# A change to a kernel

A Trainium2 kernel in raw Bass. Each change is traced through the code before it is run; then its result is given, and at the end why.

## The inputs

From the reference program:

~~~python
D_MODEL = 1024
BATCH = 1
SEQ = 1024
DEPTH = 1
D_MIX = D_MODEL
RWKV_HEADS = 8
RWKV_HEAD_DIM = 64
D_RWKV = RWKV_HEADS * RWKV_HEAD_DIM
DECAY_RANK = 64
ICLR_RANK = 64
GATE_RANK = 128
D_SHIFT = 3 * D_RWKV + DECAY_RANK + ICLR_RANK + GATE_RANK
S5_GROUP_CH = 16
D_S5 = D_MIX - D_RWKV
S5_GROUPS = D_S5 // S5_GROUP_CH
S5_STATE = 64
D_IN = D_SHIFT + D_S5
N_MEM = 256
XATTN_HEADS = 4
XATTN_HEAD_DIM = D_MODEL // XATTN_HEADS
N_EXPERT_GROUPS = 4
EXPERTS_PER_GROUP = 8
N_EXPERTS = N_EXPERT_GROUPS * EXPERTS_PER_GROUP
EXPERT_TOP_K = 2
D_EXPERT = 512
MOE_BLOCK = 128
RMS_EPS = 1e-6
GN_EPS = 64e-5
L2_EPS = 1e-12
kernel_name = "hybrid_rwkv7_s5_memxattn_hiermoe"
~~~

The reference program's inputs, by name, type and shape:

~~~text
x: float32 [1, 1024, 1024]
mem: float32 [1, 256, 1024]
norm_mix_w: float32 [1, 1024]
w_in: float32 [1, 1024, 2304]
mu_shift: float32 [1, 1792]
w0: float32 [1, 512]
w_decay_up: float32 [1, 64, 512]
a0: float32 [1, 512]
w_iclr_up: float32 [1, 64, 512]
w_gate_up: float32 [1, 128, 512]
k_k: float32 [1, 512]
k_a: float32 [1, 512]
r_k: float32 [1, 8, 64]
ln_x_w: float32 [1, 512]
ln_x_b: float32 [1, 512]
s5_lam_re: float32 [1, 32, 64]
s5_lam_im: float32 [1, 32, 64]
s5_log_dt: float32 [1, 32]
s5_b_re: float32 [1, 32, 64, 16]
s5_b_im: float32 [1, 32, 64, 16]
s5_c_re: float32 [1, 32, 16, 64]
s5_c_im: float32 [1, 32, 16, 64]
s5_d: float32 [1, 32, 16]
w_glu: float32 [1, 512, 512]
b_glu: float32 [1, 512]
w_mix_out: float32 [1, 1024, 1024]
norm_xattn_w: float32 [1, 1024]
norm_mem_w: float32 [1, 1024]
w_q: float32 [1, 1024, 1024]
w_k: float32 [1, 1024, 1024]
w_v: float32 [1, 1024, 1024]
w_o: float32 [1, 1024, 1024]
norm_moe_w: float32 [1, 1024]
w_router_group: float32 [1, 1024, 4]
b_router_group: float32 [1, 4]
w_router_expert: float32 [1, 4, 1024, 8]
b_router_expert: float32 [1, 4, 8]
w_exp_gate: float32 [1, 32, 1024, 512]
w_exp_up: float32 [1, 32, 1024, 512]
w_exp_down: float32 [1, 32, 512, 1024]
norm_final_w: float32 [1024]
~~~

## The kernel

This version passes the check below. Parts that the changes do not touch are left out, as marked.

~~~python
from contextlib import ExitStack
import concourse.bass as bass
import numpy as np
from concourse import mybir
F32 = mybir.dt.float32
I32 = mybir.dt.int32
U32 = mybir.dt.uint32
ALU = mybir.AluOpType
ACT = mybir.ActivationFunctionType
AX_X = mybir.AxisListType.X
ds = bass.ds
P = 128
D = 1024
T = 1024
KT = D // P
TT = T // P
HEADS, HD = 8, 64
J = HEADS * HD // P
CH = 64
NC = T // CH
# ... lines 21 to 41 left out
NROWS = _at
def program(nc, I, out, stop=99):
    ctx = ExitStack()
    with ctx:
        def sb(name, shape, dt=F32):
            return ctx.enter_context(nc.sbuf_tensor(name, shape, dt))
        sems = {}
        def sem(name):
            if name not in sems:
# ... lines 51 to 57 stand in the diff
            "pool_marks": ["consts_a", "consts_b", "reset_a", "reset_b", "bd_zero", "toe_zero", "router_consts"],
        }
        def once(event):
            return next((name, events.index(event) + 1) for name, events in ONCE.items() if event in events)
        def reach(event):
            return sem(once(event)[0]), 1
        def reached(event):
            return sem(once(event)[0]), once(event)[1]
        arena = sb("arena", [P, 50 * 1024])
        def unit(a, n=1):
            return arena[:, a * 1024:(a + n) * 1024]
        ident = sb("ident", [P, P])
# ... lines 70 to 73 left out
        lmask = sb("lmask", [P, 6, HD])
# ... lines 75 to 78 left out
        omka = sb("omka", [P, J])
        rkc = sb("rkc", [P, J, 2])
        small = sb("small", [P, 64])
        banks = [ctx.enter_context(nc.psum_tensor(f"bank{i}", [P, 512], F32)) for i in range(8)]
# ... lines 83 to 90 left out
        AR = unit(26, 8).rearrange("p (j c x) -> p j c x", j=J, c=NC)
        BK = unit(34, 8).rearrange("p (j c x) -> p j c x", j=J, c=NC)
# ... lines 93 to 99 left out
        SHIFTED = [12, 13] + [4 * kind + j for j in range(J) for kind in range(3)]
# ... lines 101 to 107 left out
        avecs = [unit(32 if j < J - 1 else 12) for j in range(J)]
        tmps = [unit(33 if j < J - 1 else 13) for j in range(J)]
        gcol = sb("gcol", [P, NC, J])
        wdi = unit(46)[:, 128:640]
        wgu = unit(42)[:, 0:512]
        resets = [unit(40 if j < J - 1 else 14) for j in range(J)]
        Vt = unit(4, 4).rearrange("p (i c) -> p i c", i=TT)
        Gt = unit(0, 4).rearrange("p (i c) -> p i c", i=TT)
        rks = sb("rks", [P, TT, HEADS])
        Yt = unit(16, 4).rearrange("p (i c) -> p i c", i=TT)
        def half(u, i):
            return unit(u + i // 2)[:, 512 * (i % 2):512 * (i % 2) + 512]
# ... lines 120 to 125 stand in the diff
        PM = [unit(8 + i).rearrange("p (h x) -> p h x", h=HEADS) for i in range(4)]
        TTbd = [jx(half(12, i)) for i in range(4)]
        LTbd = [jx(half(15, i)) for i in range(2)]
        Xbd = [jx(half(22, i)) for i in range(2)]
        TS = [half(23, i).rearrange("p (a j x) -> p a j x", a=2, j=J) for i in range(2)]
# ... lines 131 to 137 stand in the diff
                  (3, 0): (1, 0), (3, 1): (1, 1), (4, 0): (1, 2), (4, 1): (1, 3)}
        def pairs(eng, pair):
            pair(eng, -1, 1, True, False)
            with eng.Fori(0, 3) as i:
                pair(eng, i * 2, 0, True, True)
                pair(eng, i * 2 + 1, 1, True, True)
            pair(eng, 6, 0, True, True)
            pair(eng, 7, 1, False, True)
        gtmp = unit(42, 4)
# ... lines 147 to 257 left out
        def _(pool):
# ... lines 259 to 266 left out
            step(pool.memset(ident[:, :], 0.0))
            keep(ident[:, :], ALU.not_equal, 0, [[-1, P]], 1, 1.0)
# ... lines 269 to 274 left out
            pool.nop().then_inc(*reach("consts_a"))
# ... lines 276 to 280 left out
            step(pool.memset(lmask[:, :, :], 0.0))
            for h in (0, 64):
# ... lines 283 to 286 left out
                for lv in range(6):
                    m = 1 << lv
                    v = lmask[h:h + 64, lv, :].rearrange("p (b x) -> p b x", x=2 * m)
# ... lines 290 to 292 left out
            pool.nop().then_inc(*reach("consts_b"))
            pool.wait_ge(sem("w1_evac"), 8)
            pool.dma_start(d_w1, unit(26, 4)).then_inc(sem("s5_stored"), 16)
            pool.wait_ge(*reached("w2_ready"))
            pool.dma_start(d_w2, w2all).then_inc(sem("s5_stored"), 16)
            pool.wait_ge(*reached("trig_ready"))
            pool.dma_start(d_trig, unit(38, 4)).then_inc(sem("s5_stored"), 16)
            pool.wait_ge(*reached("kk_ready"))
# ... lines 301 to 303 left out
            for event, unit_ in (("reset_a", resets[0]), ("reset_b", resets[J - 1])):
                if event == "reset_a":
                    pool.wait_ge(sem("s5_stored"), 64)
                else:
                    pool.wait_ge(sem("elem_done"), J - 1)
                step(pool.memset(unit_, 1.0))
                step(pool.memset(unit_.rearrange("p (c x) -> p c x", x=CH)[:, :, 0:1], 0.0))
                pool.sem_inc(*reach(event))
# ... lines 312 to 318 stand in the diff
            pool.wait_ge(*reached("states_done"))
            step(pool.memset(Toe, 0.0))
            pool.sem_inc(*reach("toe_zero"))
            pool.wait_ge(sem("x_attn"), 4 + 2 * TT)
            for v, pat, base in ((io32, [[1, NE]], 0), (io4b, [[1, NG]], 8), (io8b, [[1, EPG]], 16), (io128, [[P, NE]], 0),
                                 (ioM, [[P, 7]], P), (ioO, [[1, OVER]], 0)):
                step(pool.iota(v, pat, base=base, channel_multiplier=0, allow_small_or_imprecise_dtypes=True))
            step(pool.iota(tokid, [[P, TT]], base=0, channel_multiplier=1))
            step(pool.memset(zint, 0))
            pool.sem_inc(*reach("router_consts"))
# ... lines 329 to 337 left out
            def gather_block(s, n, ns, lead):
                idx_loaded, xb_loaded = (sem("idx_loaded0"), sem("xb_loaded0")) if s == 0 else (sem("idx_loaded1"), sem("xb_loaded1"))
                pool.wait_ge(sem("xT_ps"), n * 2 + 2 * lead)
                pool.dma_start(idx[s], d_slot[ds(n * P, P), :]).then_inc(idx_loaded, 16)
# ... lines 342 to 362 left out
        def _(sp):
# ... lines 364 to 366 left out
            for name, (a, k) in ROWS.items():
                src = I[name][0]
                if name == "r_k":
                    src = src.rearrange("(j h) c -> j (h c)", j=J)
# ... lines 371 to 381 left out
            sp.dma_start(d_y[NE * P:SLOTS, :].rearrange("(b p) d -> p b d", p=P),
                         zeros.rearrange("p (o d) -> p o d", o=1).to_broadcast((P, OVER, D))).then_inc(sem("y_zeroed"), 16)
            sp.dma_start(wdi[0:64, :], I["w_decay_up"][0]).then_inc(sem("lora_loaded"), 16)
            sp.dma_start(wdi[64:128, :], I["w_iclr_up"][0]).then_inc(sem("lora_loaded"), 16)
            def load_tile(pos, s, column):
                sp.wait_ge(sem("z_done"), pos * 2 + 2)
                sp.dma_start(wring[s], w_in[:, :, ds(column, P)]).then_inc(sem("win_loaded0") if s == 0 else sem("win_loaded1"), 16)
# ... lines 389 to 393 left out
            with sp.Fori(0, J // 2) as jj:
# ... lines 395 to 398 left out
            sp.wait_ge(*reached("bd_zero"))
            sp.wait_ge(sem("tokens_evac"), 2 * TT)
            def stage(p, par):
                for h in range(2):
                    c = p * 2 + h
                    loaded = sem("ops_loaded0") if h == 0 else sem("ops_loaded1")
                    sp.wait_ge(sem("bkt_ps"), c + 1)
                    sp.wait_ge(sem("y_ps"), c + 1)
# ... lines 407 to 412 stand in the diff
                    loaded = sem("uv_loaded0") if h == 0 else sem("uv_loaded1")
                    sp.wait_ge(sem("y_ps"), p * 2 + (h + 3))
                    for v in (UV, V0):
                        sp.dma_start(v[h][64:128, :, :], Vt[64 * h:64 * h + 64, ds(p, 1), :].rearrange("p o (h v) -> p (o h) v", h=HEADS)
                                     ).then_inc(loaded, 16)
            def stage_pair(sp, p, par, prep, state):
                if prep:
                    stage(p + 1, 1 - par)
# ... lines 421 to 428 stand in the diff
            for a in range(TAU):
                sp.dma_start(Xg[GC * a:GC * a + GC, :, :], d_u[:, a, :].rearrange("(g i) c -> i g c", i=GC)).then_inc(sem("xg_loaded"), 16)
            sp.dma_start(w2all, d_w2).then_inc(sem("w2_loaded"), 16)
            sp.wait_ge(sem("Y_ready"), 2 + NC)
            sp.dma_start(unit(42, 4), d_trig).then_inc(sem("trig_loaded"), 16)
            sp.wait_ge(*reached("toe_zero"))
            for a in range(TAU):
                sp.dma_start(Toe[GC * a:GC * a + GC, :, GC * a:P], d_kk.rearrange("p (g x) -> p g x", g=GROUPS)[:, :, 0:P - GC * a]).then_inc(sem("toe_loaded"), 16)
            sp.dma_start(lnwb[:, 0:512], I["ln_x_w"].to_broadcast((P, 512))).then_inc(sem("ln_loaded"), 16)
            sp.dma_start(lnwb[:, 512:1024], I["ln_x_b"].to_broadcast((P, 512))).then_inc(sem("ln_loaded"), 16)
# ... lines 439 to 456 left out
            with sp.Fori(0, TT // 2) as ii:
                for s in range(2):
                    sp.wait_ge(sem("mix_ps"), ii * 4 + (2 * s + 2))
                    sp.dma_start(tokring[s], ymixT[:, :, ds(ii * 256 + s * 128, P)]).then_inc(sem("tok0_loaded") if s == 0 else sem("tok1_loaded"), 16)
# ... lines 461 to 465 left out
            with sp.Fori(0, KT // 2) as mm:
                for s in range(2):
                    sp.wait_ge(sem("k_ps"), mm * 2 + (s + 1))
                    sp.dma_start(wkr[s], wk[:, :, ds(mm * 256 + s * P, P)]).then_inc(sem("wk_loaded0") if s == 0 else sem("wk_loaded1"), 16)
            sp.wait_ge(sem("v_ps"), 4)
            sp.dma_start(wvo, I["w_o"][0].rearrange("(k p) n -> p k n", p=P)).then_inc(sem("wo_loaded"), 16)
            def load_expert(s, e, n, lead):
# ... lines 473 to 475 left out
                sp.dma_start(WG[s], I["w_exp_gate"][0, ds(e, 1)].rearrange("o (p k) n -> p (o k) n", p=P)).then_inc(g, 16)
                if lead:
                    sp.wait_ge(sem("up_ps"), n + lead)
                sp.dma_start(WU[s], I["w_exp_up"][0, ds(e, 1)].rearrange("o (p k) n -> p (o k) n", p=P)).then_inc(u, 16)
                if lead:
                    sp.wait_ge(sem("dn_ps"), n * 2 + 2 * lead)
                sp.dma_start(WD[s], I["w_exp_down"][0, ds(e, 1)].rearrange("o (p k) n -> p (o k) n", p=P)).then_inc(d, 16)
# ... lines 483 to 488 left out
            sp.dma_start(brt[:, 0:NG], I["b_router_group"].to_broadcast((P, NG))).then_inc(sem("router_loaded"), 16)
            sp.dma_start(brt[:, NG:NG + NE], I["b_router_expert"].rearrange("a g e -> a (g e)").to_broadcast((P, NE))).then_inc(sem("router_loaded"), 16)
# ... lines 491 to 500 left out
            with sp.Fori(0, OVER) as o:
                with sp.If(o < n_over):
                    e = sp.value_load(eid_i[0:1, ds(o, 1)], min_val=0, max_val=NE - 1)
# ... lines 504 to 506 left out
            sp.dma_start(wfin, I["norm_final_w"].rearrange("(o d) -> o d", o=1).to_broadcast((P, D))).then_inc(sem("wfin_loaded"), 16)
# ... lines 508 to 512 left out
        def norm_pe(pe, base, tiles):
            with pe.Fori(0, tiles // 2) as i:
                for s in range(2):
                    pe.wait_ge(sem("xs_ready"), i * 2 + (base + s + 1))
                    for q in range(2):
                        pe.wait_ge(sem("hT_ready"), i * 4 + (2 * base + 2 * s + q + 1))
                        for k in range(4):
                            t = pe.transpose(banks[4 + 2 * s + q][:, k * P:(k + 1) * P], xs[s][:, 4 * q + k, :], ident[:, :])
                        t.then_inc(sem("xsT_ps"), 1)
        @block.tensor
        def _(pe):
# ... lines 524 to 526 left out
            pe.transpose(banks[7][:, 0:NROWS], prow[0:NROWS, :], ident[0:NROWS, 0:NROWS]).then_inc(*reach("pcol_ps"))
            norm_pe(pe, 0, TT)
            pe.wait_ge(sem("hT_ready"), 4 + 2 * TT)
            pe.wait_ge(*reached("ldrow_ready"))
            pe.transpose(banks[4][:, 0:16], ldrow, ident[0:16, 0:16]).then_inc(*reach("dt_ps"))
            pe.wait_ge(sem("s5_loaded"), 96)
            for a in range(2):
                for r in range(4):
                    m = pe.transpose(banks[5 + a][0:64, r * P:(r + 1) * P], Craw[a][:, r, :], ident[:, :])
            m.then_inc(*reach("c_ps"))
# ... lines 537 to 548 left out
            pe.wait_ge(*reached("v1_ready"))
            for a in range(2):
                for q4 in range(4):
# ... lines 552 to 554 left out
                    for x in range(4):
                        m = pe.transpose(banks[4 + n % 2][:, x * P:(x + 1) * P], V1[a][:, 4 * q4 + x, :], ident[:, :])
# ... lines 557 to 559 left out
            pe.wait_ge(*reached("w2_ready"))
            for q4 in range(4):
                for h in range(2):
# ... lines 563 to 565 left out
                    for x in range(4):
                        q = 4 * q4 + x
                        o = banks[6 + h][0:16, x * P:(x + 1) * P]
                        r = slice(64 * h, 64 * h + 64)
# ... lines 570 to 575 left out
            for j in range(J):
# ... lines 577 to 597 left out
            for i in range(TT):
# ... lines 599 to 601 left out
                for j in range(J):
                    pe.transpose(banks[b][:, j * P:(j + 1) * P], PT[:, 8 + j, i * P:(i + 1) * P], ident[:, :])
                pe.matmul(banks[b + 1][:, :], PT[:, 13, i * P:(i + 1) * P], wgu[:, :], start=True, stop=True).then_inc(sem("tok_ps"), 1)
            pe.wait_ge(sem("elem_done"), J)
            pe.wait_ge(*reached("rkc_ready"))
            pe.wait_ge(sem("kk_norm"), 2 * J)
            for i in range(TT):
                for j in range(J):
                    m = pe.matmul(banks[4][:, 8 * i + 2 * j:8 * i + 2 * j + 2], PT[:, j, i * P:(i + 1) * P], rkc[:, j, :], start=True, stop=True)
            m.then_inc(*reach("rks_ps"))
            pe.wait_ge(sem("tokens_evac"), 2 * TT)
# ... lines 613 to 618 stand in the diff
                c, q = p * 2 + h, 2 * par + h
# ... lines 620 to 668 stand in the diff
                if prep:
                    for h in range(2):
                        prepare_pe(n, np_, h, not state)
                for lv in range(1, 6):
                    for gap in range(2):
                        for h in range(2 if prep else 0):
                            if gap == 0:
                                pe.wait_ge(sem("TS_ready"), n * 12 + (2 * lv - 1 + h))
                                for j in range(J):
                                    m = pe.matmul(LB[h][:, j * 64:j * 64 + 64], LTbd[h][:, j, :], TS[h][:, 0, j, :], start=True, stop=True)
# ... lines 679 to 685 stand in the diff
                                    m = pe.matmul(banks[3 + h][:, 256 + j * 64:256 + j * 64 + 64], Xbd[h][:, j, :], TS[h][:, 1, j, :], start=True, stop=True)
                                m.then_inc(sem("D_ps"), 1)
                        if state and (lv, gap) in PIECES:
                            state_pe(p, par, *PIECES[lv, gap])
            pairs(pe, pair_pe)
            pe.wait_ge(sem("xg_loaded"), 16 * TAU)
            pe.wait_ge(sem("w1_loaded"), 16)
            for q4 in range(4):
                for a in range(2):
# ... lines 695 to 707 left out
            for q4 in range(4):
                for h in range(2):
# ... lines 710 to 712 left out
                    for x in range(4):
                        q = 4 * q4 + x
                        o = banks[n % 4][:, x * P:(x + 1) * P]
                        r = slice(64 * h, 64 * h + 64)
# ... lines 717 to 733 left out
            for i in range(TT):
                if i >= 2:
                    pe.wait_ge(sem("ymix_rwkv"), i - 1)
                for j in range(J):
                    m = pe.transpose(banks[4 + i % 2][:, j * P:(j + 1) * P], Yt[:, i, j * P:(j + 1) * P], ident[:, :])
# ... lines 739 to 774 left out
            def queries(t):
                for m in range(KT):
                    if m % 4 == 0:
                        pe.wait_ge(sem("qr_ready"), t * 2 + (m // 4 + 1))
                    for k in range(KT):
                        mm = pe.matmul(banks[m // 4][:, (m % 4) * P:(m % 4 + 1) * P], wq[:, k, m * P:(m + 1) * P], hB[:, k, ds(t * P, P)],
# ... lines 781 to 783 left out
            def attend(t, s, last):
# ... lines 785 to 795 left out
                for i in range(2):
                    for h in range(XH):
                        m = pe.transpose(banks[4 + i][:, h * P:(h + 1) * P], pr_[:, h, i * P:(i + 1) * P], ident[:, :])
# ... lines 799 to 826 left out
            m.then_inc(*reach("logits_ps"))
            pe.wait_ge(*reached("marks_ready"))
            pe.wait_ge(*reached("consts_b"))
            pe.matmul(banks[1][:, 0:256], strictU[:, :], MS.rearrange("p i e -> p (i e)"), start=True, stop=False)
            pe.matmul(banks[1][:, 0:256], ones[:, :], MA.rearrange("p i e -> p (i e)"), start=False, stop=True)
            pe.matmul(banks[1][:, 256:288], ones[:, :], c32[0], start=True, stop=True).then_inc(*reach("ranks_ps"))
# ... lines 833 to 836 left out
            def tokens_pe(s, n, ns):
                pe.wait_ge(sem("xb_loaded0") if s == 0 else sem("xb_loaded1"), ns * 16 + 16)
                for q in range(2):
                    pe.wait_ge(sem("xbT_ready"), n * 2 + (q + 1))
                    for k in range(4):
                        m = pe.transpose(banks[q][:, k * P:(k + 1) * P], xb[s][:, 4 * q + k:D:KT], ident[:, :])
# ... lines 843 to 856 left out
            def hidden_pe(n):
                pe.wait_ge(sem("hid_ready"), n + 2)
                pe.wait_ge(sem("hidT_ready"), n + 1)
                for k in range(4):
                    m = pe.transpose(banks[4][:, k * P:(k + 1) * P], hid[:, k:FE:4], ident[:, :])
# ... lines 862 to 892 left out
        def norm_act(act, src, junk, base, tiles, use, stored=False, halves=None):
            with act.Fori(0, tiles) as i:
                if halves is not None:
                    act.wait_ge(halves, i * 2 + 6)
                act.activation(junk, src[:, ds(i, 1), :].rearrange("p o d -> p (o d)"), ACT.Square, accum_out=ss[:, ds(i, 1)]).then_inc(sem("ss_ready"), 1)
# ... lines 898 to 901 left out
            with act.Fori(0, tiles // 2) as i:
                for s in range(2):
# ... lines 904 to 906 left out
                    act.activation(xs[s], src[:, ds(i * 2 + s, 1), :].rearrange("p o (k d) -> p (o k) d", k=KT),
                                   ACT.Copy, scale=rstd[:, ds(i * 2 + s, 1)]).then_inc(sem("xs_ready"), 1)
        @block.scalar
        def _(act):
            act.wait_ge(*reached("pcol_ps"))
            act.activation(pcol[:, :], banks[7][:, 0:NROWS], ACT.Copy).then_inc(*reach("pcol_ready"))
# ... lines 913 to 916 left out
            act.activation(a5["dt"], banks[4][:, 0:16], ACT.Exp).then_inc(*reach("s5_dt"))
            act.wait_ge(*reached("s5_angle"))
# ... lines 919 to 921 left out
            act.activation(a5["cs"], a5["ra"], ACT.Sin).then_inc(*reach("s5_trig"))
            act.wait_ge(*reached("c_ps"))
            act.wait_ge(sem("s5_loaded"), 96)
            for a in range(2):
                for h in range(2):
                    for r in range(4):
                        act.activation(Cst[a][64 * h:64 * h + 64, 4 * r:4 * r + 4, :],
                                       banks[5 + a][0:64, r * P:(r + 1) * P].rearrange("n (q h o) -> n h q o", h=2, o=GC)[:, h, :, :],
                                       ACT.Copy).then_inc(sem("c_evac"), 1)
            act.sem_inc(sem("z_evac"), 4)
            def u_act(j):
                for h in range(2):
                    act.wait_ge(sem("z_done"), 4 + 2 * j + h + 1)
                    act.activation(uT[:, j, :].rearrange("p (a c) -> p a c", a=TAU)[:, :, 64 * h:64 * h + 64],
                                   banks[2 * (j % 2) + h][:, :].rearrange("p (c a) -> p a c", a=TAU), ACT.Copy).then_inc(sem("z_evac"), 1)
            def tile_act(pos):
                s = pos % 2
                act.wait_ge(sem("pt_ready"), pos - 4 + 1)
                for h in range(2):
                    act.wait_ge(sem("z_done"), 4 + 2 * pos + h + 1)
                    act.activation(zbuf[s][:, 1 + 512 * h:513 + 512 * h], banks[2 * s + h][:, :], ACT.Copy).then_inc(sem("z_evac"), 1)
            for j in range(4):
                u_act(j)
            for n in range(8):
                act.wait_ge(sem("w1_ps"), n + 1)
                act.activation(W1[n // 4][:, 4 * (n % 4):4 * (n % 4) + 4, :].rearrange("p q x -> p (q x)"), banks[4 + n % 2][:, :], ACT.Copy).then_inc(sem("w1_evac"), 1)
            tile_act(4)
            tile_act(5)
            for n in range(8):
                act.wait_ge(sem("kk_ps"), n + 1)
                q4, h = n // 2, n % 2
                act.activation(KK[:, 8 * q4 + h:8 * q4 + 8:2, :], banks[6 + h][0:16, :].rearrange("p (q x) -> p q x", q=4), ACT.Copy).then_inc(sem("kk_evac"), 1)
# ... lines 954 to 958 left out
            act.activation(small[:, 63:64], small[:, 8:9], ACT.Copy).then_inc(*reach("dwda_ready"))
            for j in range(J):
# ... lines 961 to 983 left out
                for h in range(2):
                    act.activation(tmp[:, 512 * h:512 * h + 512], banks[4 + h][:, :], ACT.Sqrt).then_inc(sem("kk_norm"), 1)
            for i in range(TT):
                b = 2 * (i % 2)
                act.wait_ge(sem("tok_ps"), i + 1)
                act.activation(Vt[:, i, :], banks[b][:, :], ACT.Copy).then_inc(sem("tokens_evac"), 1)
                act.activation(Gt[:, i, :], banks[b + 1][:, :], ACT.Copy).then_inc(sem("tokens_evac"), 1)
            act.wait_ge(*reached("rks_ps"))
# ... lines 992 to 997 stand in the diff
                a.then_inc(event, 1)
            def pair_act(act, p, par, prep, state):
                n, np_ = p + 1, 1 - par
                for h in range(2 if prep else 0):
                    q, c = 2 * np_ + h, n * 2 + h
                    act.wait_ge(sem("PM_ready"), c * 2 + 4)
                    diag(LTbd[h], lambda a: PM[q][0:64, a:HEADS:2, 0:64], sem("LTbd_ready"))
                    act.wait_ge(sem("bkt_ps"), c + 3)
                    act.activation(BKT[q].rearrange("p j x -> p (j x)"), banks[3 + h][:, :], ACT.Copy)
                    act.wait_ge(sem("TS_new"), n * 12 + (h + 1))
                    diag(TTbd[q], lambda a: TS[h][64 * a:64 * a + 64, 1, :, :], sem("TS_ready"))
                for lv in range(1, 6):
                    for gap in range(2):
                        for h in range(2 if prep else 0):
                            if gap == 0:
                                act.wait_ge(sem("Xst_ready"), n * 10 + (2 * lv - 1 + h))
                                diag(Xbd[h], lambda a: Xst[h][64 * a:64 * a + 64, :, :], sem("Xbd_ready"))
                            else:
                                act.wait_ge(sem("TS_new"), n * 12 + (2 * lv + 1 + h))
                                diag(TTbd[2 * np_ + h], lambda a: TS[h][64 * a:64 * a + 64, 1, :, :], sem("TS_ready"))
                        if state and (lv, gap) in PIECES:
                            h, piece = PIECES[lv, gap]
                            c = p * 2 + h
# ... lines 1021 to 1031 stand in the diff
                act.activation(E5[n % 2][:, 512 * (n // 2):512 * (n // 2) + 512], banks[n % 4][:, :], ACT.Copy).then_inc(sem("e_evac"), 1)
            for n in range(8):
                act.wait_ge(sem("y5_ps"), n + 1)
                q4, h = n // 2, n % 2
                act.activation(y5.rearrange("p (g c) -> p g c", g=GROUPS)[:, 8 * q4 + h:8 * q4 + 8:2, :],
                               banks[n % 4][:, :].rearrange("p (q c) -> p q c", q=4), ACT.Gelu_apprx_tanh).then_inc(sem("gelu_done"), 1)
                if n == 3:
                    act.wait_ge(*reached("gn_centred"))
                    act.activation(gtmp, unit(16, 4), ACT.Square).then_inc(*reach("gn_sq"))
            act.wait_ge(*reached("gn_var"))
            act.activation(gstat[:, 1, :], gstat[:, 1, :], ACT.Sqrt).then_inc(*reach("gn_std"))
# ... lines 1043 to 1047 left out
            for i in range(TT):
                act.wait_ge(sem("ymixT_ps"), i + 1)
                act.activation(ymixT[:, 0:4, i * P:(i + 1) * P], banks[4 + i % 2][:, :].rearrange("p (k t) -> p k t", k=4), ACT.Copy).then_inc(sem("ymix_rwkv"), 1)
# ... lines 1051 to 1055 left out
            with act.Fori(0, KT // 2) as mm:
                for s in range(2):
                    act.wait_ge(sem("k_ps"), mm * 2 + (s + 3))
                    act.activation(kT[:, ds(mm * 2 + s, 1), :].rearrange("p o m -> p (o m)"), banks[s][:, 0:MEM], ACT.Copy).then_inc(sem("kT_ready"), 1)
            def queries_act(t, s):
                for h in range(2):
                    act.wait_ge(sem("q_ps"), t * 2 + (h + 1))
                    act.activation(qr[s][:, 4 * h:4 * h + 4, :].rearrange("p k t -> p (k t)"), banks[h][:, :], ACT.Copy).then_inc(sem("qr_ready"), 1)
            def attend_act(t, s, last):
# ... lines 1065 to 1071 left out
                for i in range(2):
                    act.activation(pT[:, i, :, :].rearrange("p h t -> p (h t)"), banks[4 + i][:, :], ACT.Copy).then_inc(sem("pT_ready"), 1)
                act.wait_ge(sem("o_ps"), t + 1)
                for h in range(2):
                    act.activation(oR[s][:, 4 * h:4 * h + 4, :].rearrange("p k t -> p (k t)"), banks[6 + h][:, :], ACT.Copy).then_inc(sem("o_ready"), 1)
# ... lines 1077 to 1085 left out
            act.activation(e8[0][:, :, 0:NG], e8[0][:, :, 0:NG], ACT.Exp).then_inc(*reach("exp_l1"))
            act.wait_ge(*reached("dv_ready"))
            act.activation(s8[6], s8[6], ACT.Exp).then_inc(*reach("exp_dv"))
# ... lines 1089 to 1098 left out
            def hidden_act(n):
                act.wait_ge(sem("hidT_ps"), n + 2)
                act.wait_ge(sem("dn_ps"), n * 2 + 4)
                act.activation(hidT.rearrange("p k t -> p (k t)"), banks[4][:, :], ACT.Copy).then_inc(sem("hidT_ready"), 1)
            def down_act(s, n, ns):
# ... lines 1104 to 1106 left out
                act.activation(ysb[s][:, 0:512], banks[5][:, :], ACT.Copy).then_inc(sem("y_evac0"), 1)
                act.wait_ge(sem("y_evac0"), n + 2)
                act.wait_ge(sem("y_evac1"), n + 2)
                act.dma_start(d_y[ds(n * P, P), :], ysb[s]).then_inc(stored, 16)
# ... lines 1111 to 1124 left out
            with act.Fori(0, TT) as i:
                act.wait_ge(sem("y_added"), i * 2 + 2)
                act.activation(unit(16), Xr[:, ds(i, 1), :].rearrange("p o d -> p (o d)"), ACT.Square, accum_out=ss[:, ds(i, 1)]).then_inc(sem("ss_ready"), 1)
# ... lines 1128 to 1130 left out
        def norm_dve(dve, wname, dst, base, tiles, use):
# ... lines 1132 to 1136 left out
            with dve.Fori(0, tiles // 2) as i:
                for s in range(2):
                    for q in range(2):
# ... lines 1140 to 1142 left out
                        dve.tensor_tensor(dst[:, 4 * q:4 * q + 4, ds(i * 256 + s * 128, P)],
                                          banks[4 + 2 * s + q][:, :].rearrange("p (k t) -> p k t", k=4),
                                          gain[:, 4 * q:4 * q + 4, :].to_broadcast((P, 4, P)), ALU.mult).then_inc(sem("hT_ready"), 1)
        @block.vector
        def _(dve):
# ... lines 1148 to 1169 left out
            m.then_inc(*reach("rkc_ready"))
            dve.wait_ge(sem("s5_loaded"), 96)
            dve.tensor_copy(ldrow.rearrange("p (h n) -> p h n", h=2), ldt.rearrange("p (h o) -> p h o", o=1).to_broadcast((16, 2, NS))).then_inc(*reach("ldrow_ready"))
# ... lines 1173 to 1191 left out
            dve.tensor_scalar(A["ra"], A["ra"], float(np.pi / 2), None, ALU.add).then_inc(*reach("s5_angle"))
# ... lines 1193 to 1214 left out
            q_ = lambda v, n: v.rearrange("p (q o) -> p q o", o=1).to_broadcast((P, PAIRS, n))
# ... lines 1216 to 1225 left out
            def kq(v, k0, n, rev=False):
                return v[:, k0:k0 + n, :].rearrange("p k (q o) -> p q k o", o=1).to_broadcast((P, PAIRS, n, GC))
            def qx(v, n):
                return v.rearrange("p q (o x) -> p q o x", o=1).to_broadcast((P, PAIRS, n, GC))
            w4 = lambda v: v.rearrange("p q (k x) -> p q k x", x=GC)
            sc = s5_tmp[:, 0:2304].rearrange("p (q k x) -> p q k x", q=PAIRS, k=9)
            for a in range(2):
# ... lines 1233 to 1237 left out
                else:
                    dve.scalar_tensor_tensor(W2[1].rearrange("p q x -> p (q x)"), W2[1].rearrange("p q x -> p (q x)"), -1.0,
                                             sc.rearrange("p q k x -> p (q k x)"), ALU.mult, ALU.subtract).then_inc(*reach("w2_ready"))
# ... lines 1241 to 1252 left out
            m.then_inc(*reach("v1_ready"))
# ... lines 1254 to 1263 left out
            while n < SC:
                b = [v.rearrange("p (q o) -> p q o", o=1).to_broadcast((P, PAIRS, n)) for v in (A[p1[0]], A[p1[1]])]
# ... lines 1266 to 1270 left out
            dve.sem_inc(*reach("trig_ready"))
            dve.wait_ge(sem("kk_evac"), 8)
            d3 = s5_tmp[0:16, 0:512].rearrange("p (g x) -> p g x", g=GROUPS)
            tt(d3, ident[0:16, 0:16].rearrange("p (o x) -> p o x", o=1).to_broadcast((16, GROUPS, GC)),
               s5d.rearrange("p (g o) -> p g o", o=1).to_broadcast((16, GROUPS, GC)), ALU.mult)
            dve.tensor_tensor(KK[:, :, 0:GC], KK[:, :, 0:GC], d3, ALU.add).then_inc(*reach("kk_ready"))
# ... lines 1277 to 1284 left out
            dve.wait_ge(*reached("consts_b"))
# ... lines 1286 to 1290 left out
            for j in range(J):
# ... lines 1292 to 1298 left out
                dve.wait_ge(*reached("reset_a" if j < J - 1 else "reset_b"))
# ... lines 1300 to 1313 left out
                dve.wait_ge(sem("gexp_ready"), 3 * j + 3)
                dve.drain()
                dve.scalar_tensor_tensor(AR[:, j, :, 0:64], ch(kk), -1.0, ch(gprev), ALU.mult, ALU.mult)
                dve.tensor_tensor(AR[:, j, :, 64:128], ch(r), ch(gexp), ALU.mult)
                dve.tensor_tensor(avec, avec, kk, ALU.mult)
                dve.tensor_tensor(BK[:, j, :, 64:128], ch(k), ch(ginv), ALU.mult)
                dve.drain()
                dve.tensor_tensor(BK[:, j, :, 0:64], ch(avec), ch(ginv), ALU.mult)
# ... lines 1322 to 1329 stand in the diff
            def prepare_dve(n, par, h, first):
                c, q = n * 2 + h, 2 * par + h
                dve.wait_ge(sem("y_ps"), c + 1)
                for x in range(2):
                    dve.wait_ge(sem("pm_ps"), c * 2 + (x + 1))
                    dve.tensor_tensor(PM[q][:, 4 * x:4 * x + 4, :], banks[x][:, :].rearrange("p (h x) -> p h x", h=4),
                                      heads(pmask[:, :], 4), ALU.mult).then_inc(sem("PM_ready"), 1)
# ... lines 1337 to 1343 stand in the diff
                dve.drain()
                v = TS[h].rearrange("p a j x -> p (a j) x")
                dve.tensor_tensor(v, v, heads(eye[:, :], 2 * J), ALU.add).then_inc(sem("TS_new"), 1)
            def pair_dve(dve, p, par, prep, state):
                n, np_ = p + 1, 1 - par
                if prep:
                    for h in range(2):
                        prepare_dve(n, np_, h, not state)
                for lv in range(1, 6):
                    for gap in range(2):
                        if gap == 1:
                            dve.drain()
                        for h in range(2 if prep else 0):
                            if gap == 0:
                                dve.wait_ge(sem("X_ps"), n * 10 + (2 * lv - 1 + h))
# ... lines 1359 to 1384 stand in the diff
            dve.wait_ge(sem("xg_loaded"), 16 * TAU)
            dve.tensor_copy(Rtab.rearrange("p (q c) -> p q c", q=PAIRS), q_(A["r8"], SC))
            dve.drain()
            dve.memset(Rtab.rearrange("p (q c) -> p q c", q=PAIRS)[:, :, 0:1], 0.0)
            dve.wait_ge(sem("e_evac"), 8)
            dve.wait_ge(sem("trig_loaded"), 16)
            z4 = [zst[0], zst[1], rot[0], rot[1]]
            cmul((E5[0], E5[1]), (trig[0], trig[1]), (E5[0], E5[1]), z4, conj=True)
# ... lines 1393 to 1397 left out
            for o, c in enumerate((ALU.subtract, ALU.add)):
# ... lines 1399 to 1403 left out
                if o == 1:
                    m.then_inc(*reach("sprev_ready"))
# ... lines 1406 to 1408 left out
            bc = lambda v: v.rearrange("p (g o) -> p g o", o=1).to_broadcast((P, TT * HEADS, HD))
            dve.wait_ge(sem("Y_ready"), 2 + NC)
# ... lines 1411 to 1413 left out
            dve.tensor_tensor(Y3, Y3, bc(gstat[:, 0, :]), ALU.subtract).then_inc(*reach("gn_centred"))
# ... lines 1415 to 1420 left out
            dve.tensor_scalar(gstat[:, 1, :], gstat[:, 1, :], 1.0 / HD, 64e-5, ALU.mult, ALU.add).then_inc(*reach("gn_var"))
# ... lines 1422 to 1425 left out
            ln = lambda a: lnwb[:, 512 * a:512 * a + 512].rearrange("p (o c) -> p o c", o=1).to_broadcast((P, TT, 512))
# ... lines 1427 to 1430 left out
            dve.tensor_tensor(Yt, Yt, Gt, ALU.mult).then_inc(*reach("gn_done"))
# ... lines 1432 to 1442 left out
            with dve.Fori(0, TT // 2) as ii:
                for s in range(2):
                    for h in range(2):
                        dve.wait_ge(sem("mix_ps"), ii * 4 + (4 + 2 * s + h + 1))
                        v = Xr[:, ds(ii * 2 + s, 1), 512 * h:512 * h + 512].rearrange("p o d -> p (o d)")
# ... lines 1448 to 1457 left out
            def attend_dve(t, s):
# ... lines 1459 to 1466 left out
                dve.tensor_tensor(pr_, pr_, ssum[s].rearrange("p (h o) -> p h o", o=1).to_broadcast((P, XH, MEM)), ALU.mult).then_inc(sem("p_ready"), 1)
                for h in range(2):
                    dve.wait_ge(sem("oproj_ps"), t * 2 + (h + 1))
                    v = Xr[:, ds(t, 1), 512 * h:512 * h + 512].rearrange("p o d -> p (o d)")
# ... lines 1471 to 1479 left out
            b3 = lambda v, n: v.rearrange("p (o e) -> p o e", o=1).to_broadcast((P, TT, n))
            c3 = lambda v, n: v.rearrange("p (i o) -> p i o", o=1).to_broadcast((P, TT, n))
# ... lines 1482 to 1495 left out
            dve.tensor_tensor(e8[0][:, :, 0:NG], l1, c3(m1, NG), ALU.subtract).then_inc(*reach("l1_ready"))
            tt(e8[1][:, :, 0:NG], b3(io32[:, 0:NG], NG), c3(grp, NG), ALU.is_equal)
            tt(l2.rearrange("p i (g e) -> p i g e", g=NG), LG[:, :, NG:36].rearrange("p i (g e) -> p i g e", g=NG),
               e8[1][:, :, 0:NG].rearrange("p i (g o) -> p i g o", o=1).to_broadcast((P, TT, NG, EPG)), ALU.mult)
# ... lines 1500 to 1505 left out
            dve.tensor_tensor(s8[6], v1, v0, ALU.subtract).then_inc(*reach("dv_ready"))
# ... lines 1507 to 1523 left out
            dve.tensor_tensor(c32[0], MA[:, TT - 1, :], MS[:, TT - 1, :], ALU.add).then_inc(*reach("marks_ready"))
            dve.wait_ge(*reached("ranks_ps"))
            tt(cmpb, banks[1][:, 256:288].rearrange("p (e o) -> p e o", o=1).to_broadcast((P, NE, 7)),
               ioM.rearrange("p (o m) -> p o m", o=1).to_broadcast((P, NE, 7)), ALU.is_gt)
# ... lines 1528 to 1542 left out
            tt(cmpo, c32[2].rearrange("p (o e) -> p o e", o=1).to_broadcast((P, OVER, NE)),
               ioO.rearrange("p (b o) -> p b o", o=1).to_broadcast((P, OVER, NE)), ALU.is_le)
# ... lines 1545 to 1549 left out
            dve.tensor_copy(eid_i[:, 0:1], eid_i[:, 0:1]).then_inc(*reach("slots_ready"))
# ... lines 1551 to 1555 left out
            def tokens_dve(s, n, lead):
                dve.wait_ge(sem("up_ps"), n + lead)
                for q in range(2):
                    dve.wait_ge(sem("xT_ps"), n * 2 + (4 + q + 1))
                    dve.tensor_tensor(xbT[s][:, 4 * q:4 * q + 4, :], banks[q][:, :].rearrange("p (k t) -> p k t", k=4),
                                      gp[:, 4 * q:4 * q + 4, :].to_broadcast((P, 4, P)), ALU.mult).then_inc(sem("xbT_ready"), 1)
# ... lines 1562 to 1612 left out
~~~

## The check

Each version is built for the chip and then run in the instruction-level simulator with its race detector on. The run must end, and the outputs must be finite and agree with the reference within bounds. A version can fail by a data race, a semaphore race, a deadlock, NaN or inf, wrong values, a read of memory that it has not written, or a refusal by the build. The simulator fills memory that was never written with NaN and refuses most reads of bytes that still belong to an earlier tile. The race detector takes semaphore waits and drains, with what follows from them, as order. Queue order serves between TensorE's matmuls and transposes, except in the row-tile case below; on another engine it does not order a compute instruction's write after an earlier compute instruction's read, whatever the distance. It also counts as data races, when nothing orders them, two engines on one PSUM bank and 32-partition quadrant, reads included; two matmuls from different row tiles of one tiling mode into one bank and quadrant; and two Pool instructions in which different Q7 cores both read or both write the same 16 partitions, the cores being counted from each operand's start partition. A wait on an engine's compute instruction covers its earlier compute instructions. Most reads of SBUF or PSUM bytes last written under another tensor's name are refused, padding included.

## Change 1, to the kernel above

~~~diff
--- before.py
+++ after.py
@@ -51,7 +51,7 @@
                 sems[name] = ctx.enter_context(nc.semaphore(name))
             return sems[name]
         ONCE = {
-            "dve_marks": ["rkc_ready", "ldrow_ready", "s5_angle", "w2_ready", "v1_ready", "trig_ready", "kk_ready", "states_done",
+            "dve_marks": ["rkc_ready", "ldrow_ready", "s5_angle", "w2_ready", "v1_ready", "trig_ready", "kk_ready", "bd_zero2", "states_done",
                           "sprev_ready", "gn_centred", "gn_var", "gn_done", "l1_ready", "dv_ready", "marks_ready", "slots_ready"],
             "act_marks": ["pcol_ready", "s5_dt", "s5_trig", "dwda_ready", "rks_ready", "gn_sq", "gn_std", "exp_l1", "exp_dv"],
             "pe_marks": ["pcol_ps", "dt_ps", "c_ps", "rks_ps", "logits_ps", "ranks_ps"],
@@ -120,6 +120,7 @@
         jx = lambda v: v.rearrange("p (j x) -> p j x", j=J)
         ARc = [jx(half(42, i)) for i in range(4)]
         BKz = [unit(44 + s).rearrange("p (h x) -> p h x", h=HEADS) for s in range(2)]
+        BKc = [jx(half(20, i)) for i in range(2)]
         BKT = [jx(half(46, i)) for i in range(4)]
         UV = [half(48, i).rearrange("p (h v) -> p h v", h=HEADS) for i in range(2)]
         V0 = [half(49, i).rearrange("p (h v) -> p h v", h=HEADS) for i in range(2)]
@@ -131,7 +132,6 @@
         Xst = [jx(unit(24)[:, 256 * i:256 * i + 256]) for i in range(2)]
         Qst = jx(unit(24)[:, 512:768])
         Zbd = jx(unit(14)[:, 0:512])
-        Zst = jx(unit(14)[:, 512:768])
         Ztmp = jx(unit(14)[:, 768:1024])
         LB = [banks[2], banks[6]]
         PIECES = {(1, 0): (0, 0), (1, 1): (0, 1), (2, 0): (0, 2), (2, 1): (0, 3),
@@ -312,7 +312,7 @@
             pool.wait_ge(sem("pt_ready"), 2 + 14)
             step(pool.memset(unit(44, 2), 0.0))
             pool.wait_ge(sem("elem_done"), J)
-            for v in (unit(12, 2), unit(14)[:, 0:768], unit(15), unit(22), unit(49)[0:64, :]):
+            for v in (unit(14)[:, 0:512], unit(49)[0:64, :]):
                 step(pool.memset(v, 0.0))
             pool.sem_inc(*reach("bd_zero"))
             pool.wait_ge(sem("Y_ready"), 2 + NC)
@@ -407,6 +407,7 @@
                     for q in range(2):
                         sp.dma_start(BKz[h][64 * q:64 * q + 64, q:HEADS:2, :],
                                      BK[64 * q:64 * q + 64, :, ds(c, 1), :].rearrange("p j o x -> p j (o x)")).then_inc(loaded, 16)
+                    sp.dma_start(BKc[h], BK[:, :, ds(c, 1), :].rearrange("p j o x -> p j (o x)")).then_inc(loaded, 16)
                     sp.dma_start(ARc[2 * par + h], AR[:, :, ds(c, 1), :].rearrange("p j o x -> p j (o x)")).then_inc(loaded, 16)
             def stage_values(p):
                 for h in range(2):
@@ -421,8 +422,8 @@
                 if state:
                     stage_values(p)
             pairs(sp, stage_pair)
-            sp.wait_ge(sem("ops_loaded0"), 48 * (NC // 2))
-            sp.wait_ge(sem("ops_loaded1"), 48 * (NC // 2))
+            sp.wait_ge(sem("ops_loaded0"), 64 * (NC // 2))
+            sp.wait_ge(sem("ops_loaded1"), 64 * (NC // 2))
             sp.wait_ge(sem("s5_stored"), 64)
             sp.wait_ge(sem("u_stored"), 16)
             sp.dma_start(unit(26, 4), d_w1).then_inc(sem("w1_loaded"), 16)
@@ -613,6 +614,7 @@
             pe.wait_ge(*reached("rks_ready"))
             pe.wait_ge(*reached("consts_b"))
             pe.wait_ge(*reached("bd_zero"))
+            pe.wait_ge(*reached("bd_zero2"))
             pe.sem_inc(sem("bkt_ps"), 2)
             pe.sem_inc(sem("y_ps"), 4)
             def state_pe(p, par, h, piece):
@@ -620,49 +622,47 @@
                 if piece == 0:
                     pe.wait_ge(sem("Z_ready"), c + 1)
                     pe.wait_ge(sem("uv_loaded0") if h == 0 else sem("uv_loaded1"), p * 32 + 32)
-                    for x in range(HEADS):
-                        o = banks[5][64 * (x % 2):64 * (x % 2) + 64, (x // 2) * 64:(x // 2) * 64 + 64]
-                        pe.matmul(o, ARc[q][:, x // 2, 0:64], Zbd[:, x // 2, 64 * (x % 2):64 * (x % 2) + 64], start=True, stop=False)
-                        m = pe.matmul(o, PM[q][:, x, 0:64], V0[h][:, x, :], start=False, stop=True)
-                    m.then_inc(sem("Q_ps"), 1)
                     pe.wait_ge(sem("Y_ready"), c + 1)
                     for j in range(J):
-                        pe.matmul(banks[7][64 * h:64 * h + 64, j * P:(j + 1) * P], ARc[q][:, j, 64:128], Zbd[:, j, :],
-                                  start=(j == 0), stop=False, skip_group_check=True)
+                        pe.matmul(banks[7][:, j * P:(j + 1) * P], ARc[q][:, j, :], Zbd[:, j, :], start=(j == 0), stop=False, skip_group_check=True)
+                    for x in range(HEADS):
+                        m = pe.matmul(banks[7][0:64, x * 64:x * 64 + 64], PM[q][:, x, 0:64], V0[h][:, x, :], start=False, stop=(x == HEADS - 1),
+                                      skip_group_check=True)
+                    m.then_inc(sem("Q_ps"), 1)
                 elif piece == 1:
                     pe.wait_ge(sem("Q_ready"), c + 1)
                     pe.wait_ge(sem("TS_ready"), p * 12 + (11 + h))
                     for j in range(J):
-                        m = pe.matmul(banks[5][:, 256 + j * 64:256 + j * 64 + 64], TTbd[q][:, j, :], Qst[:, j, :], start=True, stop=True)
+                        m = pe.matmul(banks[5][:, j * 64:j * 64 + 64], TTbd[q][:, j, :], Qst[:, j, :], start=True, stop=True)
                     m.then_inc(sem("U_ps"), 1)
                 elif piece == 2:
                     pe.wait_ge(sem("U_ready"), c * 2 + 2)
-                    for x in range(HEADS):
-                        o = banks[5][64 * (x % 2):64 * (x % 2) + 64, (x // 2) * 64:(x // 2) * 64 + 64]
-                        m = pe.matmul(o, BKT[q][:, x // 2, 64 * (x % 2):64 * (x % 2) + 64], UV[h][:, x, :], start=True, stop=True)
+                    for j in range(J):
+                        m = pe.matmul(banks[5][:, j * P:(j + 1) * P], BKT[q][:, j, :], UV[h][:, 2 * j:2 * j + 2, :].rearrange("p h v -> p (h v)"),
+                                      start=True, stop=True)
                     m.then_inc(sem("M_ps"), 1)
                 else:
                     for x in range(HEADS):
-                        m = pe.matmul(banks[7][64 * h:64 * h + 64, x * 64:x * 64 + 64], PM[q][:, x, 64:128], UV[h][:, x, :],
+                        m = pe.matmul(banks[7][64:128, x * 64:x * 64 + 64], PM[q][:, x, 64:128], UV[h][:, x, :],
                                       start=False, stop=(x == HEADS - 1), skip_group_check=True)
                     m.then_inc(sem("y_ps"), 1)
             def prepare_pe(n, par, h, first):
                 c, q = n * 2 + h, 2 * par + h
-                pe.wait_ge(sem("ops_loaded0") if h == 0 else sem("ops_loaded1"), n * 48 + 48)
+                pe.wait_ge(sem("ops_loaded0") if h == 0 else sem("ops_loaded1"), n * 64 + 64)
                 for x in range(HEADS):
                     if x % 4 == 0:
                         pe.wait_ge(sem("PM_ready"), c * 2 + (x // 4 + 1))
                     m = pe.matmul(banks[x // 4][:, (x % 4) * P:(x % 4 + 1) * P], BKz[h][:, x, :], ARc[q][:, x // 2, :], start=True, stop=True)
                     if x % 4 == 3:
                         m.then_inc(sem("pm_ps"), 1)
-                for x in range(HEADS):
-                    o = LB[h][64 * (x % 2):64 * (x % 2) + 64, (x // 2) * 64:(x // 2) * 64 + 64]
-                    m = pe.matmul(o, ARc[q][:, x // 2, 0:64], BKz[h][:, x, 0:64], start=True, stop=True)
+                for j in range(J):
+                    m = pe.matmul(LB[h][0:64, j * P:(j + 1) * P].rearrange("p (x s) -> p x s", x=2), ARc[q][:, j, 0:64],
+                                  BKz[h][:, 2 * j:2 * j + 2, 0:64], start=True, stop=True)
                 m.then_inc(sem("L_ps"), 1)
                 if not first:
                     pe.wait_ge(sem("TS_ready"), n * 12 + (h - 1))
-                for x in range(HEADS):
-                    m = pe.matmul(banks[3 + h][:, x * 64:x * 64 + 64], BKz[h][:, x, :], ident[:, 64 * (x % 2):64 * (x % 2) + 64], start=True, stop=True)
+                for j in range(J):
+                    m = pe.transpose(banks[3 + h][:, j * P:(j + 1) * P], BKc[h][:, j, :], ident[:, :])
                 m.then_inc(sem("bkt_ps"), 1)
             def pair_pe(pe, p, par, prep, state):
                 n, np_ = p + 1, 1 - par
@@ -679,7 +679,7 @@
                                 m.then_inc(sem("X_ps"), 1)
                             else:
                                 pe.wait_ge(sem("Xst_ready"), n * 10 + (2 * lv - 1 + h))
-                                for j in range(J):
+                                for j in range(J if lv < 5 else 0):
                                     pe.matmul(banks[3 + h][:, j * 64:j * 64 + 64], TTbd[2 * np_ + h][:, j, :], Xst[h][:, j, :], start=True, stop=True)
                                 pe.wait_ge(sem("Xbd_ready"), n * 10 + (2 * lv - 1 + h))
                                 for j in range(J):
@@ -992,6 +992,7 @@
             act.activation(rks.rearrange("p i h -> p (i h)"), banks[4][:, 0:64], ACT.Copy).then_inc(*reach("rks_ready"))
             act.sem_inc(sem("Y_ready"), 2)
             act.wait_ge(*reached("bd_zero"))
+            act.wait_ge(*reached("bd_zero2"))
             def diag(dst, src, event=None):
                 for q in range(2):
                     a = act.activation(dst[64 * q:64 * q + 64, :, 64 * q:64 * q + 64], src(q), ACT.Copy)
@@ -1021,11 +1022,11 @@
                             if piece == 1:
                                 act.wait_ge(sem("U_ps"), c + 1)
                                 for q in range(2):
-                                    act.activation(UV[h][0:64, q:HEADS:2, :], jx(banks[5][64 * q:64 * q + 64, 256:512]), ACT.Copy).then_inc(sem("U_ready"), 1)
+                                    act.activation(UV[h][0:64, q:HEADS:2, :], jx(banks[5][64 * q:64 * q + 64, 0:256]), ACT.Copy).then_inc(sem("U_ready"), 1)
                             elif piece == 3:
                                 act.wait_ge(sem("y_ps"), c + 5)
                                 act.activation(Yt[64 * h:64 * h + 64, ds(p, 1), :].rearrange("p o c -> p (o c)"),
-                                               banks[7][64 * h:64 * h + 64, :], ACT.Copy).then_inc(sem("Y_ready"), 1)
+                                               banks[7][64:128, :], ACT.Copy).then_inc(sem("Y_ready"), 1)
             pairs(act, pair_act)
             for n in range(8):
                 act.wait_ge(sem("e_ps"), n + 1)
@@ -1322,8 +1323,11 @@
                 dve.tensor_tensor(r, r, k, ALU.mult)
                 dve.tensor_copy(gcol[:, :, j:j + 1], ch(gexp)[:, :, 63:64]).then_inc(sem("elem_done"), 1)
                 dve.drain()
+            for v in (unit(12, 2), unit(15), unit(22)):
+                m = dve.memset(v, 0.0)
+            m.then_inc(*reach("bd_zero2"))
             dve.wait_ge(*reached("bd_zero"))
-            dve.wait_ge(*reached("consts_b"))
+            dve.drain()
             dve.sem_inc(sem("Z_ready"), 1)
             heads = lambda m, n: m.rearrange("p (o x) -> p o x", o=1).to_broadcast((m.shape[0], n, m.shape[1]))
             dve.sem_inc(sem("PM_ready"), 2)
@@ -1337,7 +1341,8 @@
                 if not first:
                     dve.wait_ge(sem("TS_ready"), n * 12 + (h - 1))
                 dve.wait_ge(sem("L_ps"), c + 1)
-                dve.tensor_tensor(TS[h][:, 0, :, :], jx(LB[h][:, 0:256]), heads(lmask[:, 0, :], J), ALU.mult)
+                for x in range(2):
+                    dve.tensor_tensor(TS[h][64 * x:64 * x + 64, 0, :, :], jx(LB[h][0:64, :])[:, :, 64 * x:64 * x + 64], heads(lmask[0:64, 0, :], J), ALU.mult)
                 dve.drain()
                 for x in range(2):
                     dve.tensor_tensor(TS[h][64 * x:64 * x + 64, 1, :, :], PM[q][0:64, x:HEADS:2, 0:64], heads(lmask1T[0:64, :], J), ALU.mult)
@@ -1359,26 +1364,28 @@
                                 dve.tensor_tensor(Xst[h], jx(LB[h][:, 0:256]), heads(lmask[:, lv, :], J), ALU.mult).then_inc(sem("Xst_ready"), 1)
                             else:
                                 dve.wait_ge(sem("D_ps"), n * 10 + (2 * lv - 1 + h))
-                                v = TS[h].rearrange("p a j x -> p (a j x)")
-                                dve.tensor_tensor(v, v, banks[3 + h][:, :], ALU.add).then_inc(sem("TS_new"), 1)
+                                a = 0 if lv < 5 else 256
+                                v = TS[h].rearrange("p a j x -> p (a j x)")[:, a:512]
+                                dve.tensor_tensor(v, v, banks[3 + h][:, a:512], ALU.add).then_inc(sem("TS_new"), 1)
                         if state and (lv, gap) in PIECES:
                             h, piece = PIECES[lv, gap]
                             c = p * 2 + h
                             if piece == 0:
                                 dve.wait_ge(sem("Q_ps"), c + 1)
-                                dve.tensor_copy(Qst.rearrange("p j x -> p (j x)"), banks[5][:, 0:256]).then_inc(sem("Q_ready"), 1)
+                                for x in range(2):
+                                    m = dve.tensor_copy(Qst[64 * x:64 * x + 64, :, :], jx(banks[7][0:64, :])[:, :, 64 * x:64 * x + 64])
+                                m.then_inc(sem("Q_ready"), 1)
                             elif piece == 2:
                                 dve.drain()
                                 dve.wait_ge(sem("M_ps"), c + 1)
-                                dve.tensor_tensor(Ztmp, Zst, jx(banks[5][:, 0:256]), ALU.add)
+                                diagonal = [(slice(64 * x, 64 * x + 64), slice(64 * x, 64 * x + 64)) for x in range(2)]
+                                for r, x in diagonal:
+                                    dve.tensor_tensor(Ztmp[r, :, :], Zbd[r, :, x], jx(banks[5][r, :])[:, :, x], ALU.add)
                                 dve.drain()
-                                gc = gcol[:, ds(c, 1), :].rearrange("p o j -> p (o j)").rearrange("p (j o) -> p j o", o=1)
-                                for x in range(2):
-                                    r = slice(64 * x, 64 * x + 64)
-                                    gx = gcol[64 * x:64 * x + 64, ds(c, 1), :].rearrange("p o j -> p (o j)").rearrange("p (j o) -> p j o", o=1)
-                                    m = dve.tensor_tensor(Zbd[r, :, 64 * x:64 * x + 64], Ztmp[r, :, :], gx.to_broadcast((64, J, 64)), ALU.mult)
+                                for r, x in diagonal:
+                                    g = gcol[r, ds(c, 1), :].rearrange("p o j -> p (o j)").rearrange("p (j o) -> p j o", o=1)
+                                    m = dve.tensor_tensor(Zbd[r, :, x], Ztmp[r, :, :], g.to_broadcast((64, J, 64)), ALU.mult)
                                 m.then_inc(sem("Z_ready"), 1)
-                                dve.tensor_tensor(Zst, Ztmp, gc.to_broadcast((P, J, 64)), ALU.mult)
                 dve.drain()
             pairs(dve, pair_dve)
             dve.sem_inc(*reach("states_done"))
~~~

### Trace

1. The hunks, in order.
 - ONCE: adds `bd_zero2` to `dve_marks`, after `kk_ready`.
 - `BKc = half(20, i)`: a new view of unit 20.
 - `Zst` goes; Pool's zeroing shrinks to unit 14 columns 0:512 and unit 49.
 - SP: a fourth DMA per chunk, with totals of 64 per pair.
 - PE: waits on `bd_zero2`. Piece 0 puts Q and Y in bank 7, all 128 partitions. U moves to bank 5 columns 0:256 and M to all of bank 5. Piece 3 always writes bank 7 partitions 64:128.
 - PE prepare: L in `LB[h][0:64]` by four matmuls; BKT by `pe.transpose` of `BKc`. At lv 5 the first-half matmuls are skipped.
 - ACT: waits on `bd_zero2`, reads U at 0:256, and reads Y from `banks[7][64:128, :]`.
 - DVE: memsets units 12, 13, 15, 22; L masking by halves; TS update by half at lv 5; Q from bank 7; the Z update reads `Zbd`.

2. Mark numbering. `once` gives `events.index(event) + 1`, so `bd_zero2` is value 8 and `states_done` 9. DVE reaches `kk_ready` before its element loop, `bd_zero2` after it and `states_done` last. All are DVE increments in list order, so the counts hold.

3. Does anything still use units 12, 13, 15, 22 when DVE zeroes them? Pool did this after `elem_done` J, which DVE itself raises last in its loop, followed by `dve.drain()`. Pool's `s5_stored` 64 wait precedes `pool.sem_inc(*reach("reset_a"))`, and DVE waits for `reset_a`. DVE therefore knows the printed orders Pool had. The layout of some earlier users is in left-out lines. `m.then_inc` on the third memset covers the first two, and PE and ACT wait for it.

4. The removed DVE wait on `consts_b`: an earlier `dve.wait_ge(*reached("consts_b"))` stands before the `for j in range(J)` loop, so nothing is lost.

5. `BKc`. Half 0 and half 1 are both in unit 20; Yt takes 16 to 19 and Xbd 22, so the printed views do not meet it. SP writes after `bd_zero` and `tokens_evac`. Restaging waits `bkt_ps >= c + 1`; with a start of 2, chunk c-2's transpose raises it to c+1, and that chunk used the same h. Four DMAs of 16 make 64 per pair: `n * 64 + 64` and the final `64 * (NC // 2)` agree.

6. L and BKT shapes. The L output is 64 partitions by [2, 64] at columns j*128, with matching moving data `BKz[h][:, 2j:2j+2, 0:64]`. DVE reads columns 64x of each j into partitions 64x, so heads 2j+x land as before. The transpose gives columns (j, 64x + key), the same as the old x*64 layout. The M matmul then has heads' products on diagonal blocks, which are what DVE reads. Shapes are sound.

7. Z update without `Zst`. The drain opening piece 2 orders the earlier `Zbd` and `Ztmp` accesses; a second drain separates the `Zbd` read from its write. PE's reads of `Zbd` in piece 0 precede the `M_ps` increment DVE waits for. No hazard here.

8. Bank 5. U is written after `Q_ready`; M overwrites U after `U_ready >= c*2+2`, which is ACT's second read. The next U write comes after piece 0's `Z_ready` wait, which covers DVE's read of M. Ordered.

9. Accumulation in bank 7. `start=(j == 0)` covers all partitions, so the bank's written-bits clear in four quadrants; j = 1..3 overwrite, and the PM products add on 0:64, later on 64:128. The Trainium skill's PSUM page says `first_mm` clears the whole 2 KiB bank over the quadrants written, which fits this sequence as long as the previous content is finished with.

10. Is it finished with? Before the change, chunk c's Y sat in partitions 64h, so consecutive chunks used opposite halves. Now every chunk writes Y in 64:128, and piece 0 writes both halves. The guard is the unchanged `pe.wait_ge(sem("Y_ready"), c + 1)`. ACT starts it with `act.sem_inc(sem("Y_ready"), 2)` and adds 1 per Y read. At c=0 the value 1 is needed and 2 is present. At c=1 the value 2 is needed: already present before chunk 0's Y read. At c=2, 3 is needed, which only says chunk 0's read ended. At c=15, 16 is needed, which says chunk 13 was read. The guard covers chunk c-2, whereas the bank now needs chunk c-1.

11. Does another wait cover chunk 0's read before chunk 1's piece 0, at (3, 0)? `Z_ready >= 2` comes from DVE after `M_ps`; DVE does not wait for the Y read. `uv_loaded1` comes from SP, whose waits are on `y_ps`, a PE count, and on nothing of ACT's Y read.

12. PE's prep waits at lv 3, gap 0: `TS_ready >= n*12 + 5 + h`, at most n*12+6. ACT raises TS_ready by 2 in prepare, 2 at (1,1), 2 at (2,1), and the (2,1) diagonals come before the piece 3 code in ACT's loop body. So n*12+6 is reached before ACT's `act.wait_ge(sem("y_ps"), c + 5)` and its copy. `Xbd_ready` of lv 3 would come after that copy, but PE waits for it at gap 1, after piece 0 of (3, 0). No printed wait of PE closes the gap. In the last pair prep is false and even these waits vanish.

13. Consequence: PE's `banks[7][:, j * P:(j + 1) * P]` with `ARc[q][:, j, :]` writes quadrants 2 and 3 while ACT's copy from `banks[7][64:128, :]` for chunk 0 is unordered with it. That is both a same-bytes conflict and a same-bank-and-quadrant conflict of two engines. The PSUM page says hardware does not arbitrate such a collision.

14. Remaining places. Qst is read by PE before `M_ps`, so its rewrite is ordered. DVE's Q read on partitions 0:64 precedes `Q_ready`, hence PE's later pieces. At lv 5 only columns 256:512 are computed and added, matching what TTbd takes from `TS[h][..., 1, ...]`.

15. Weighing. No shape, build or count fault appears in the printed lines. The missing order on bank 7 between ACT's read of chunk c-1's Y and PE's piece 0 of chunk c exists independently of timing and first arises at c=1. The forecast is a data race reported on bank 7.

Verdict before the run: it fails with a data race (chance of passing: 5 in 100).

### Result

The version failed with a data race.

~~~text
PsumBankConflict: PSUM bank conflict (core 0): PE WRITE(bank7) and the earlier Activation READ(bank7) both use PSUM bank 7, partitions 64-95, and nothing orders them: the earlier instruction is Activation instruction #230 and engine PE is only synchronized with Activation instructions through #229.
Prior Instruction I-4927 : ACT Activation out=[dt.float32@arena_set:R[Activation_tmp_4925][[51200, 64], [1, 512]]] in=[dt.float32@bank7_set+32768:[[512, 64], [1, 512]], 0, 1, 0] func=ActivationFunctionType.Copy  update:S[Y_ready]++1
Current Instruction I-2113 :  PE Matmult wait:S[Y_ready]>=R[PE_tmp_2108] out=[dt.float32@bank7_set:[[512, 128], [1, 128]]] in=[dt.float32@arena_set+14336:[[51200, 128], [1, 128]], dt.float32@arena_set+43520:[[51200, 128], [1, 128]]] start_tensor_calc=True stop_tensor_calc=False tile_size=(128, 128) tile_position=(0, 0) 
~~~

## Trying a fix

Steps 10 to 13 found this. The earlier Activation #230 is ACT's bank7 read for `Y_ready`; the current PE Matmult is piece 0, synchronized only through #229. The repair must make chunk c wait for chunk c-1's read, so its `Y_ready` target becomes `c + 2`.

~~~diff
--- before.py
+++ after.py
@@ -623,5 +623,5 @@
                     pe.wait_ge(sem("Z_ready"), c + 1)
                     pe.wait_ge(sem("uv_loaded0") if h == 0 else sem("uv_loaded1"), p * 32 + 32)
-                    pe.wait_ge(sem("Y_ready"), c + 1)
+                    pe.wait_ge(sem("Y_ready"), c + 2)
                     for j in range(J):
                         pe.matmul(banks[7][:, j * P:(j + 1) * P], ARc[q][:, j, :], Zbd[:, j, :], start=(j == 0), stop=False, skip_group_check=True)
~~~

`Y_ready` starts at 2 and gains 1 per read, so `c + 2` means all reads through c-1. Chunk 0 passes at 2, and chunk 15 needs 17, given by chunk 14's read. ACT needs only PE's earlier piece 3 and preparation work, so no cycle arises. Bank 5, `BKc` and `Zbd` recount as ordered. The remaining risk is a hidden fault, such as an earlier user of unit 20 in left-out lines. Chance of passing: 88 in 100.

The patched version passed the check.

The run confirms that `c + 2` closes the race and that no second fault shows; the patched version was not run on a chip. The patch cures the fault. It gives up the overlap of PE's piece 0 with ACT's previous Y copy and keeps the change whole. The forecast's "ACT needs only PE's earlier piece 3 and preparation work" is too narrow: ACT also waits for DVE's `TS_new` before that copy. No cycle follows.

## Why change 1 failed

The rule comes from the check and the Trainium skill's PSUM page: two engines may not use one bank and 32-partition quadrant unordered. In the kernel before the change, two chunks of slack sufficed, because Y used `banks[7][64 * h:64 * h + 64, ...]`, so consecutive chunks used different quadrants, and Q was in bank 5. After it, each piece 0 writes all four quadrants of bank 7, for the odd chunks (piece 0 at (3, 0)) while ACT may still be reading the previous chunk's Y from `banks[7][64:128, :]`, and `c + 1` proves only the read of chunk c-2.

On a chip (not run) an overlap raises `PSUM_COLLISION` and returns wrong data, by the PSUM page; even without it, piece 0 can overwrite Y not yet copied.

The trace in hindsight. The forecast before the first run was right. Step 10 decided it by counting what the wait proves, and steps 11 and 12 tested PE's other waits. Recounted, these three hold.

Step 3 rested partly on left-out lines for the earlier users of the zeroed units. The patched version changes this one wait and passes, which settles under the check the doubts on the zeroed units and on earlier users of unit 20, where `BKc` lies.

To carry over. When a change moves an output from alternating halves of a PSUM bank to one fixed half, recount the reuse wait: a semaphore target preloaded for two chunks of slack no longer suffices by itself, and this wait or some other order must prove the read of the immediately preceding chunk.
